# A change to a kernel

A Trainium2 kernel in raw Bass. Each change is traced through the code before it is run; then its result is given, and at the end why.

## The inputs

From the reference program:

~~~python
D_MODEL = 1024
BATCH = 1
SEQ = 512
DEPTH = 1
EPS = 1e-6
CHUNK = 128
SSD_INNER = D_MODEL
SSD_HEADDIM = 64
SSD_HEADS = SSD_INNER // SSD_HEADDIM
SSD_GROUPS = 2
SSD_STATE = 128
SSD_CONV = 4
SSD_CONV_DIM = SSD_INNER + 2 * SSD_GROUPS * SSD_STATE
LRU_WIDTH = D_MODEL
LRU_BLOCKS = 4
LRU_BLOCK = LRU_WIDTH // LRU_BLOCKS
LRU_CONV = 4
LRU_C = 8.0
RET_HEADS = 4
RET_QK_DIM = D_MODEL // (2 * RET_HEADS)
RET_V_DIM = D_MODEL // RET_HEADS
RET_WIDTH = RET_HEADS * RET_V_DIM
ROPE_BASE = 10000.0
FFN_DIM = 3 * D_MODEL
FFN_CONV = 3
N_BRANCHES = 3
IN_SPLITS = (SSD_INNER, SSD_CONV_DIM, SSD_HEADS, LRU_WIDTH, LRU_WIDTH,
             RET_HEADS * RET_QK_DIM, RET_HEADS * RET_QK_DIM, RET_WIDTH, RET_WIDTH,
             N_BRANCHES * D_MODEL)
IN_PROJ_DIM = sum(IN_SPLITS)
DEPTH_2 = 2
N_A_LAYERS = DEPTH_2 // 2
N_B_LAYERS = DEPTH_2 - N_A_LAYERS
D_FF = 2816
FFN_HALF = 0.5
MEM_TOKENS = 256
MEM_HEADS = 4
MEM_HEAD_DIM = 64
MEM_WIDTH = MEM_HEADS * MEM_HEAD_DIM
def setup_inputs(seed=0):
    out = dict(first_inputs(seed))
    for name, value in second_inputs(seed + 1).items():
        if name != "x":
            out[name + "_2"] = value
    return out
def setup_inputs(seed=0):
    import zlib
    import numpy as np
    out = dict(_drawn_inputs(seed))
    spreads = {}
    factors = {'ssd_conv_b': 2.708,
     'ssd_norm': 3.94,
     'lru_b_a': 8.0,
     'lru_b_i': 8.0,
     'norm_ffn': 2.726,
     'ffn_conv_b': 3.8,
     'mem_norm_g_2': 8.0,
     'g_mem_q_2': 8.0,
     'g_mem_k_2': 8.0,
     'g_q_lora_2': 8.0,
     'g_q_nope_2': 8.0,
     'g_q_rope_2': 8.0,
     'kv_norm_g_2': 8.0,
     'g_ckv_2': 8.0,
     'g_k_nope_2': 8.0,
     'g_k_rope_2': 8.0}
    for name, (base, spread) in spreads.items():
        noise = np.random.default_rng([zlib.crc32(name.encode()), seed]).standard_normal(out[name].shape)
        drawn = base * np.exp(spread * noise) if base else spread * noise
        out[name] = __import__('jax').numpy.asarray(drawn.astype(out[name].dtype))
    for name, factor in factors.items():
        out[name] = (out[name] * factor).astype(out[name].dtype)
    return out
~~~

## The kernel

This version passes the check below. Parts that the changes do not touch are left out, as marked.

~~~python
from contextlib import ExitStack
import numpy as np
import concourse.bass as bass
from concourse import mybir
F32 = mybir.dt.float32
F32R = mybir.dt.float32r
I32 = mybir.dt.int32
ALU = mybir.AluOpType
ACT = mybir.ActivationFunctionType
AX = mybir.AxisListType
P = 128
S = 512
D = 1024
DT = D // P
CH = S // P
EPS = 1e-6
KB = 8
RAW, HL = 4, 2
BANKS = 4
AUX = 4
SSD_HEADS, SSD_P, SSD_GROUPS = 16, 64, 2
XBC = 12
LRU_BLOCKS, LRU_C = 4, 8.0
RET_HEADS, RET_DK = 4, 128
# ... lines 25 to 47 left out
        self.n, self.t, self.s, self.panels, self.tiles, self.units = n, t, s, panels, tiles, units
def schedule():
    out, n, t, s = {}, 0, 0, 0
    for name, panels, tiles, units in STAGES:
# ... lines 52 to 54 left out
ST, PANELS = schedule()
# ... lines 56 to 60 left out
def split_count(n):
    return sum(split_by_pool(m) == split_by_pool(n) for m in range(n + 1))
# ... lines 63 to 77 left out
    for rooted, (name, tiles, dim, cols, by_scalar, slots) in enumerate(SMALL_NORMS):
        n = SmallNorm()
        n.tiles, n.dim, n.cols, n.by_scalar, n.heads = tiles, dim, cols, by_scalar, P // dim if dim < P else 1
# ... lines 81 to 113 left out
        self.heads, self.chunks, self.u0, self.t0, self.width, self.scale = heads, chunks, u0, t0, width, scale
# ... lines 115 to 130 left out
        self.sem, self.n, self.reg = sem, 0, None
# ... lines 132 to 141 left out
def build(nc, A, out):
    with ExitStack() as ctx:
        def sb(stack, name, shape, dt=F32):
            return stack.enter_context(nc.sbuf_tensor(name, shape, dt))
        def sem(name):
            return ctx.enter_context(nc.semaphore(name))
# ... lines 148 to 150 left out
        h_hi = sb(ctx, "h_hi", [P, DT, S], F32R)
        h_lo = sb(ctx, "h_lo", [P, DT, S], F32R)
        x = sb(ctx, "x", [P, DT, S])
        stage = sb(ctx, "stage", [P, 2, S])
        tmp = sb(ctx, "tmp", [P, 4, S])
# ... lines 156 to 163 left out
        with ExitStack() as one:
            with ExitStack() as r1:
                xb = sb(r1, "xb", [P, DT, S])
                xb_hi = sb(r1, "xb_hi", [P, DT, S], F32R)
                xb_lo = sb(r1, "xb_lo", [P, DT, S], F32R)
# ... lines 169 to 186 left out
            with ExitStack() as r2:
                br_hi = sb(r2, "br_hi", [P, DT, S], F32R)
                br_lo = sb(r2, "br_lo", [P, DT, S], F32R)
                with ExitStack() as r3:
                    sg = sb(r3, "sg", [P, DT, S])
# ... lines 192 to 241 left out
        ps = ctx.enter_context(nc.psum_tensor("ps", [P, 8, S], F32))
# ... lines 243 to 245 left out
        half_rate, neg_rate, half_bias = small[:, 0:8], small[:, 64:72], (small[:, 48:56], small[:, 56:64])
# ... lines 247 to 249 left out
        states = [[tmp[:, 0], tmp[:, 1]], [tmp[:, 2], tmp[:, 3]], [spare[:, 0], spare[:, 1]]]
# ... lines 251 to 255 left out
        cq_hi, cq_lo = h_hi[:, 0:3], h_lo[:, 0:3]
# ... lines 257 to 261 left out
            def __getitem__(self, at):
                return self.first[:, at[1]] if at[1] < H2 else self.last[:, at[1] - H2]
        gain_loaded = sem("gain_loaded")
# ... lines 265 to 270 stand in the diff
        x_again = [sem(f"x_again{k}") for k in range(DT)]
        side_loaded = sem("side_loaded")
        out_stored = sem("out_stored")
# ... lines 274 to 277 left out
        panel_done = sem("panel_done")
        drained = sem("drained")
        posted = sem("posted")
        conv_done = sem("conv_done")
# ... lines 282 to 331 left out
        mem_att = [
            Attention(mem_sems, MEM_HEADS, 2, 0, 0, all_keys, MEM_D ** -0.5, True, probs, p_tok, (ps[:, 5], ps[:, 6]),
# ... lines 334 to 340 left out
        mla_first = Attention(mla_sems, BESIDE, 1, 0, 0, causal_keys, QK_DIM ** -0.5, False, probs, p_tok,
                              (ps[:, 5], ps[:, 6]), (ps[:, 7],), (ps[:, 4],), 1, 144, lambda t: (h_hi[:, t], h_lo[:, t]))
        mla_rest = Attention(mla_sems, MLA_HEADS - BESIDE, 1, BESIDE * CH, BESIDE, causal_keys, QK_DIM ** -0.5, False, probs,
                             p_tok, (ps[:, 5], ps[:, 6], ps[:, 2], ps[:, 3]), (ps[:, 7], ps[:, 1]),
                             (ps[:, 0], ps[:, 4]), 2, 144, lambda t: (h_hi[:, BESIDE + t], h_lo[:, BESIDE + t]))
        assert mla_first.n == mem_att[1].n
        UNITS = [(of_mla, u) for u in range(mla_first.n) for of_mla in (False, True)]
        TAIL = 7
        IDENT, ONES = mat["ident"], mat["ones"]
        eps_col = small[:, 160:161]
# ... lines 351 to 356 stand in the diff
        GATES = {"f1_in": 12, "s0a_in": 36, "s0b_in": 58, "s1a_in0": 80, "s1a_in": 84, "s1b_in": 102}
        EARLY = {"s0a_in": 3}
        def repeat(eng, name, group, body, steps=None, peel=False, cut=None):
            times = ST[name].tiles // group
            tail = int(ST[name].n + ST[name].panels == PANELS)
# ... lines 362 to 381 left out
        def lo_of(n):
            return lo_by_pool if split_by_pool(n) else lo_ready
        block = ctx.enter_context(nc.Block())
        @block.sync
        def _(sp):
# ... lines 387 to 397 left out
            def load(n, i=None):
                sp.wait_ge(lo_of(n), at(split_count(n), i, RAW))
                src = wst[n + RAW] if i is None else wst[bass.ds(i * RAW + (n + RAW), 1)].rearrange("a p n -> (a p) n")
                sp.dma_start(raw[:, n % RAW], src).then_inc(w_loaded[n % RAW], 16)
# ... lines 402 to 412 left out
        def _(pool):
# ... lines 414 to 426 left out
            pool.wait_ge(posted, ST["br0"].s + 8)
            pool.dma_start(rope_r[:], A["rope_r"]).then_inc(side_loaded, 16)
            pool.wait_ge(side_loaded, 16)
            pool.dma_start(tmp[:], A["ret_decay"]).then_inc(side_loaded, 16)
            pool.wait_ge(side_loaded, 32)
            split_run("retention")
            for c in range(DT):
                pool.wait_ge(posted, ST["br2"].s + c + 1)
                k = c // 2 + RET_HEADS * (c % 2)
                pool.dma_start(x_in[:, k], A["x"][:, k]).then_inc(x_again[k], 16)
            pool.wait_ge(posted, ST["s0a_out"].s + 8)
# ... lines 438 to 441 left out
            pool.wait_ge(posted, ST["s1a_out"].s + 8)
# ... lines 443 to 448 left out
            for t in range(DT):
                pool.wait_ge(posted, last.s + t + 1)
# ... lines 451 to 453 left out
        def _(pe):
# ... lines 455 to 457 left out
            late = [0]
            def three(dst, hi_w, lo_w, hi_x, lo_x, first, last):
                nc.tensor.matmul(dst, hi_w, hi_x, start=first, stop=False)
                nc.tensor.matmul(dst, hi_w, lo_x, start=False, stop=False)
                return nc.tensor.matmul(dst, lo_w, hi_x, start=False, stop=last)
            def blocks(n, k):
                sl = slice(k * P, (k + 1) * P)
                return w_hi[:, n % HL, sl], w_lo[:, n % HL, sl]
            def bank_free(t, i=None, step=0):
                if t >= BANKS:
                    pe.wait_ge(drained, at(t - BANKS + 1, i, step))
            def tile_part(n, t, hi, lo, part, parts, ktiles, i=None, nstep=0, tstep=0, ready=None, cols=S, more=None,
                          between=None):
                pe.wait_ge(lo_of(n), at(split_count(n), i, nstep))
                if part == 0:
                    bank_free(t, i, tstep)
                ks = range(part * KB, min(part * KB + KB, ktiles))
                for k in ks:
                    if between and k == between[0]:
                        between[1]()
                    if ready:
                        pe.wait_ge(ready[0], ready[1](k))
                    if more and more[1](k):
                        pe.wait_ge(more[0], more[1](k))
                    mm = three(bank(t)[:, 0:cols], *blocks(n, k - part * KB), hi[:, k], lo[:, k],
                               k == 0, k == ktiles - 1)
                mm.then_inc(panel_done, 1)
            def gemm(name, hi, lo, ready=None, ktiles=KB, groups=None, after_first=None, more=None,
                     between=None):
                st, parts = ST[name], -(-ktiles // KB)
                def body(i, o):
                    first = i is not None or o == 0
                    for b in range(4):
                        for part in range(parts):
                            start = first and b == 0
                            tile_part(st.n + (4 * o + b) * parts + part, st.t + 4 * o + b, hi, lo, part, parts, ktiles,
                                      i, 4 * parts, 4, ready if start else None, more=more if start else None,
                                      between=between if start else None)
                        if after_first and i is None and o == b == 0:
                            after_first()
                if groups is None:
                    repeat(pe, name, 4, body, peel=after_first is not None)
                for o in groups or ():
                    body(None, o)
            def h_tile(k):
                return hs[0] - DT + k + 1
            def norm_sum(ready, value, cols=S, tiles=DT):
# ... lines 505 to 507 left out
                nc.tensor.matmul(ps[:, AUX, 0:cols], ONES, acc[:, 0:cols], start=True, stop=True).then_inc(ss_done, 1)
                norms[0] += 1
                hs[0] += tiles
            def late_sum(two=False):
                late[0] += DT
                norm_sum(tile_squared, late[0], tiles=0)
                if two:
                    nc.tensor.matmul(ps[:, AUX + 1], ONES, spare[:, 0], start=True, stop=True).then_inc(ss_done, 1)
# ... lines 516 to 538 left out
            def spread_norms(*names):
                for name in names:
# ... lines 541 to 543 left out
                    for c in range(n.cols // P):
                        for head in range(n.heads):
                            rows = slice(P // n.heads * head, P // n.heads * (head + 1))
# ... lines 547 to 567 left out
            def att_start(a, score, tiles):
                pe.wait_ge(aux_used, aux[0])
                pe.wait_ge(rms_done, norms[0])
                pe.wait_ge(drained, tiles)
# ... lines 572 to 595 left out
            def first_sum():
                pe.wait_ge(ones_loaded, 16)
                pe.wait_ge(squares_summed, 1)
                nc.tensor.matmul(ps[:, AUX], ONES, x_squares[0], start=True, stop=True).then_inc(ss_done, 1)
                norms[0] += 1
                hs[0] += DT
            st = ST["lru_x"]
            for j in range(DT):
                tile_part(st.n + j, st.t + j, u_hi, u_lo, 0, 1, KB, ready=(u_ready, lambda k: k + 1) if j == 0 else None,
                          between=(4, first_sum) if j == 2 else None)
            gemm("gate1", h_hi, h_lo, (h_ready, h_tile))
            st, conv0 = ST["lru"], 0
            pe.wait_ge(const_loaded, 32)
            for b in range(LRU_BLOCKS):
                n, t = st.n + 3 * b, st.t + 6 * b
# ... lines 611 to 623 stand in the diff
                st = ST["br1"]
                for j in range(first, last):
                    tile_part(st.n + j, st.t + j, br_hi, br_lo, 0, 1, KB,
                              ready=(posted, lambda k: ST["lru"].s + k + 1) if j == 0 else None)
# ... lines 628 to 670 left out
            def spread(hd):
                if hd >= 2:
                    pe.wait_ge(grown_done, hd - 1)
                sel = ident_r[0:16, hd:hd + 1].to_broadcast([16, P])
                dst = ps[:, 4 + hd % 2]
                nc.tensor.matmul(dst, sel, acs_hi[:], start=True, stop=False)
                nc.tensor.matmul(dst, sel, acs_lo[:], start=False, stop=True).then_inc(bcast_done, 1)
            def y_diag(hd):
                t, rows, feats = y_tile(hd // 2), slice(SSD_P * (hd % 2), SSD_P * (hd % 2) + SSD_P), slice(SSD_P * hd, SSD_P * hd + SSD_P)
                if hd % 2 == 0:
                    bank_free(t)
                pe.wait_ge(m_ready, hd + 1)
                for c in range(CH):
                    mm = nc.tensor.matmul(bank(t)[rows, P * c:P * c + P], xs_tok[:, c, feats],
                                          decay[:, hd % 4, P * c:P * c + P], start=True, stop=True)
                mm.then_inc(y_done, 1)
            def chunk_state(g, c, b):
                k = (CH - 1) * g + c
                pe.wait_ge(weighed, g + 1)
                if k >= 2:
# ... lines 691 to 719 stand in the diff
                if p:
                    y_carried(p - 1)
            y_carried(DT - 1)
            gemm("z", h_hi, h_lo, groups=(0, 1))
            gemm("v", h_hi, h_lo, groups=[0])
            norm_sum(posted, ST["z"].s + 8)
            gemm("v", h_hi, h_lo, groups=[1])
            gemm("br0", br_hi, br_lo, (h_ready, h_tile))
            gemm("qk", h_hi, h_lo)
            for j in range(DT):
                tile_part(ST["g"].n + j, ST["g"].t + j, h_hi, h_lo, 0, 1, KB)
                dst = aux_tile()
                pe.wait_ge(drained, ST["qk"].t + j + 1)
                nc.tensor.matmul(dst, mat["pair_turn"], qk[:, j], start=True, stop=True).then_inc(aux_done, 1)
                dst = aux_tile()
                pe.wait_ge(drained, ST["v"].t + j + 1)
# ... lines 736 to 775 left out
            def memory_turned(drained_to, v_in):
                for j in range(2):
                    pe.wait_ge(drained, drained_to - 1 + j)
# ... lines 779 to 848 left out
            for g in range(3):
                n, t = st.n + g, st.t + 4 * g
                pe.wait_ge(lo_of(n), split_count(n))
# ... lines 852 to 856 left out
                mm.then_inc(panel_done, 1)
# ... lines 858 to 862 left out
            for hd in range(MLA_HEADS):
                t = ST["v_turned"].t + hd
                bank_free(t)
                pe.wait_ge(drained, ST["ukv"].t + 2 * hd + 2)
# ... lines 867 to 873 left out
            for g in range(5):
                n, t = st.n + g, st.t + 2 * g
                pe.wait_ge(lo_of(n), split_count(n))
# ... lines 877 to 880 left out
                mm.then_inc(panel_done, 1)
# ... lines 882 to 895 left out
            pe.wait_ge(drained, ST["wo1"].t)
# ... lines 897 to 931 left out
            ffn("s1b", new_x("wo1"), h=(h2_hi, h2_lo), mid=(Joined(mid_hi, h_hi), Joined(mid_lo, h_lo)))
        @block.scalar
        def _(act):
            norms, aux = [0], [0]
            def split(n, i=None, step=0):
                if n >= PANELS:
                    return
                r = n % RAW
                act.wait_ge(w_loaded[r], at(16 * (n // RAW + 1), i, 4 * step))
# ... lines 941 to 949 stand in the diff
                return stage[:, s % 2]
            def gemm(name, dst, func=ACT.Copy, parts=1, groups=None):
                st = ST[name]
                def body(i, o):
                    for b in range(4):
                        for part in range(parts):
                            n = st.n + (4 * o + b) * parts + part
                            split(n + 1, i, 4 * parts)
                        drain(n, st.t + 4 * o + b, dst(4 * o + b, i), i, 4 * parts, 4, func)
                if groups is None:
                    repeat(act, name, 4, body)
                for o in groups or ():
                    body(None, o)
            def to_stage(name):
                return lambda c, i: stage_slot(ST[name].s + c, i, 4)
            def to_pad(name):
                def room(c, i):
                    cv = CV[name] + c
                    if cv >= 2:
                        act.wait_ge(conv_done, at(cv - 1, i, 4))
# ... lines 970 to 976 left out
            def square(name, tile):
                n = NORM[name]
                nc.scalar.activation(tmp[:, n.slots[0], 0:n.cols], tile, ACT.Square).then_inc(act_squared, 1)
            def roots(*names):
                for name in names:
# ... lines 982 to 984 left out
                    nc.scalar.activation(small[:, n.stats], ps[:, AUX + (aux[0] - 1) % 4, 0:n.stats.stop - n.stats.start],
                                         ACT.Sqrt, bias=eps_col, scale=1.0 / n.dim).then_inc(small_rms, 1)
            def memory_root(r):
                aux[0] += 1
                act.wait_ge(aux_done, aux[0])
                nc.scalar.activation(r[:, 0:MEM], ps[:, AUX + (aux[0] - 1) % 4, 0:MEM], ACT.Sqrt, bias=eps_col,
                                     scale=1.0 / D).then_inc(mem_rms, 1)
            def att_copy(a, u):
                w, hd, q = a.width(u), u // a.per_head, P * a.chunks * (u % a.per_head)
                act.wait_ge(a.pt_done, a.u0 + u + 1)
                src = a.turned[u % len(a.turned)][:, 0:a.chunks * w]
                nc.scalar.activation(a.p_tok[:, hd % 2, 0:w // P, q:q + P * a.chunks],
                                     src.rearrange("p (c n) -> p c n", n=P * a.chunks), ACT.Copy).then_inc(a.pt_copied, 1)
            def att_unit(a, u):
# ... lines 999 to 1009 left out
                if u == a.n - 1:
                    for late in range(a.n - a.lag, a.n):
                        att_copy(a, late)
            split(0)
            for k in range(DT):
                act.wait_ge(x_loaded[k], 16)
                nc.scalar.activation(x_squares[k], x[:, k], ACT.Square).then_inc(act_squared, 1)
# ... lines 1017 to 1031 stand in the diff
            st = ST["lru"]
            split(st.n + 1)
            act.wait_ge(conv_done, DT)
            act.wait_ge(lam_ready, 1)
            for b in range(LRU_BLOCKS):
                n, t = st.n + 3 * b, st.t + 6 * b
                split(n + 2)
                for m in range(2):
                    j = 2 * b + m
# ... lines 1041 to 1047 stand in the diff
                    nc.scalar.activation(tmp[:, m], tmp[:, m], ACT.Tanh, bias=half_rate[:, j:j + 1],
                                         scale=half_rate[:, j:j + 1]).then_inc(lru_gate, 1)
                split(n + 3)
                for m in range(2):
# ... lines 1052 to 1058 stand in the diff
            pad_of = to_pad("xbc")
            def silu(c, i=None):
                act.wait_ge(conv_done, at(CV["xbc"] + c + 1, i, 4))
                tile = pick(xbc, c, i, 4)
                nc.scalar.activation(tile, tile, ACT.Silu).then_inc(act_done, 1)
            def xbc_body(i, o):
                for b in range(4):
                    c = 4 * o + b
                    split(st.n + c + 1, i, 4)
                    drain(st.n + c, st.t + c, pad_of(c, i), i, 4, 4)
                    if c >= 2:
                        silu(c - 2, i)
            repeat(act, "xbc", 4, xbc_body, peel=True)
            n, t = ST["dt"].n, ST["dt"].t
            split(n + 1)
# ... lines 1074 to 1082 stand in the diff
            act.wait_ge(aux_used, aux[0] - DT)
            nc.scalar.activation(tok[:, 2:4], tok[:, 2:4], ACT.Exp).then_inc(tail_done, 1)
            act.wait_ge(posted, ST["br1"].s + DT)
            def gate_out(j):
                drain(st.n + j, st.t + (j if j < 2 else 2 * j - 1), sg[:, j])
            def pair_out(p):
                dst = stage_slot(st.s + p)
                act.wait_ge(y_done, 2 * p + 2)
                nc.scalar.activation(dst, bank(st.t + (2 + 2 * p if p < DT - 2 else DT + p)), ACT.Copy).then_inc(drained, 1)
                if p + 2 < DT:
                    gate_out(p + 2)
# ... lines 1094 to 1096 left out
            for hd in range(SSD_HEADS):
# ... lines 1098 to 1100 left out
                for c in range(CH):
                    ins = nc.scalar.activation(decay[:, hd % 4, P * c:P * c + P], ps[:, 4 + hd % 2, P * c:P * c + P], ACT.Relu,
                                               bias=acs_tok[:, 16 * c + hd:16 * c + hd + 1], scale=-1.0)
                ins.then_inc(fall_ready, 1)
                act.wait_ge(fall_ready, hd + 1)
                nc.scalar.activation(decay[:, hd % 4], decay[:, hd % 4], ACT.Exp, scale=-1.0).then_inc(decay_done, 1)
                p, rows = hd // 2, slice(SSD_P * (hd % 2), SSD_P * (hd % 2) + SSD_P)
                if p >= 4:
                    act.wait_ge(posted, st.s + p - 3)
                nc.scalar.activation(grown[p % 4][rows, P:S], ps[rows, 4 + hd % 2, P:S], ACT.Exp).then_inc(grown_done, 1)
                if hd % 2 and hd // 2 < DT - 2:
                    split(st.n + hd // 2 + 3)
                elif hd % 2 == 0 and hd:
                    pair_out(hd // 2 - 1)
            pair_out(SSD_HEADS // 2 - 1)
            gemm("z", to_stage("z"), ACT.Silu)
            act.wait_ge(drained, st.t + st.tiles)
            for o in range(2):
                half = sg[:, 4 * o:4 * o + 4]
                if o == 0:
                    nc.scalar.activation(half, half, ACT.Sigmoid).then_inc(gate0_ready, 1)
                else:
                    root()
                gemm("v", lambda c, i: pick(sgl, c, i, 4), groups=[o])
                if o == 1:
                    nc.scalar.activation(half, half, ACT.Sigmoid).then_inc(gate0_ready, 1)
            gemm("br0", to_stage("br0"))
            gemm("qk", lambda c, i: pick(qk, c, i, 4))
            st = ST["g"]
            for j in range(DT):
# ... lines 1131 to 1133 left out
                drain(st.n + j, st.t + j, sgl[:, j], func=ACT.Silu)
            st = ST["ret_y"]
            for hd in range(RET_HEADS):
                split(st.n + 2 * hd + 1)
                for j in range(2):
# ... lines 1139 to 1141 left out
                    nc.scalar.activation(dst, bank(t), ACT.Copy).then_inc(drained, 1)
                for j in range(2):
                    k = 2 * hd + j
                    drain(st.n + k, st.t + 4 * hd + 2 + j, qk[:, hd + 4 * j], func=ACT.Sigmoid)
# ... lines 1146 to 1150 left out
            def gates(name, func, ready, first=None):
                st = ST[name]
                early = EARLY.get(name, 0)
                def body(i, o):
                    for pr in range(2):
# ... lines 1156 to 1162 left out
                        nc.scalar.activation(tmp[:, s % 2], tmp[:, s % 2], func).then_inc(act_done, 1)
                repeat(act, name, 4, body, peel=first is not None)
            gates("f1_in", ACT.Gelu_apprx_tanh,
                  lambda c, i: act.wait_ge(conv_done, at(CV["f1_in"] + c + 1, i, 2)), root)
            gemm("f1_out", to_stage("f1_out"), parts=3)
            def silus(name, first=None):
                gates(name, ACT.Silu, lambda c, i: act.wait_ge(drained, at(ST[name].t + 2 * c + 1, i, 4)), first)
# ... lines 1170 to 1185 left out
            def memory(l, k, v_in, behind=None):
                st = ST[f"mem{l}"]
                for j in range(4):
                    split(st.n + j + 1)
                    if j == 0:
                        act.wait_ge(drained, st.t)
                    drain(st.n + j, st.t + j, k[:, j] if j < 2 else v_in[:, j - 2], cols=MEM)
# ... lines 1193 to 1221 left out
            for g in range(3):
                split(st.n + g + 1)
                if g == 0:
                    act.wait_ge(drained, st.t)
                for m in range(4):
                    hd = 2 * g + m // 2
                    drain(st.n + g, st.t + 4 * g + m, (q_nope if m % 2 else k_nope)[:, hd])
# ... lines 1229 to 1245 left out
            act.wait_ge(drained, st.t - MLA_HEADS)
            squares_of(0)
            for hd in range(MLA_HEADS):
                act.wait_ge(v_turned, hd + 1)
                nc.scalar.activation(v_mla[:, :, P * hd:P * hd + P],
                                     bank(ST["v_turned"].t + hd).rearrange("p (c n) -> p c n", n=P), ACT.Copy)\
                    .then_inc(drained, 1)
            squares_of(1)
            for g in range(5):
                if g:
                    split(st.n + g + 1)
                for m in range(min(2, st.tiles - 2 * g)):
# ... lines 1258 to 1260 left out
                    drain(st.n + g, st.t + k, q_nope[:, k] if k < MLA_HEADS else q_rope[:, k - MLA_HEADS])
# ... lines 1262 to 1284 left out
        def _(dve):
# ... lines 1286 to 1288 left out
            def done(ins):
                steps.up(ins)
                dve.wait_ge(dve_step, steps.value())
            def split(n, i=None, step=0):
                if n >= PANELS or split_by_pool(n):
                    return
                dve.wait_ge(hi_ready, at(n + 1, i, step))
                v.tensor_tensor(w_lo[:, n % HL], raw[:, n % RAW], w_hi[:, n % HL].bitcast(F32), ALU.subtract)\
                    .then_inc(lo_ready, 1)
            def halves(hi, lo, src, sem=None):
                done(v.tensor_copy(hi, src))
                ins = v.tensor_tensor(lo, src, hi.bitcast(F32), ALU.subtract)
                if sem is None:
                    done(ins)
                else:
                    ins.then_inc(sem, 1)
# ... lines 1305 to 1320 left out
            def gemm(name, post, nsteps, parts=1, groups=None, before=None):
                st = ST[name]
                def body(i, o):
                    for b in range(4):
                        for part in range(parts):
                            split(st.n + (4 * o + b) * parts + part + 1, i, 4 * parts)
                        if post:
                            drained_tile(st.t + 4 * o + b, i, 4)
                            post(4 * o + b, i)
                        if before:
                            before(4 * o + b)
                if groups is None:
                    repeat(dve, name, 4, body, (steps, 4 * nsteps))
                for o in groups or ():
                    body(None, o)
# ... lines 1336 to 1349 left out
            def scaled(n, t, dst, i=None, step=0, scale=rstd[:]):
                dve.wait_ge(panel_done, at(n + 1, i, step))
                v.tensor_tensor(dst, bank(t), scale, ALU.mult).then_inc(drained, 1)
            def times_gain(hi, lo, src, gain, sem):
# ... lines 1354 to 1392 left out
            def squares(name, *tiles):
                n = NORM[name]
                for j, tile in enumerate(tiles):
                    v.tensor_tensor(tmp[:, n.slots[j], 0:n.cols], tile, tile, ALU.mult).then_inc(sq_ready, 1)
# ... lines 1397 to 1436 left out
            def residual(scale, name, gain, base=None, to=(h_hi, h_lo), old=None):
                st = ST[name]
                def post(c, i):
                    src = stage[:, (st.s + c) % 2]
# ... lines 1441 to 1447 left out
                    if gain is None:
                        ins.then_inc(posted, 1)
# ... lines 1450 to 1470 left out
            for k in range(1, DT):
                dve.wait_ge(act_squared, k + 1)
                ins = v.tensor_tensor(x_squares[0], x_squares[0], x_squares[k], ALU.add)
# ... lines 1474 to 1479 stand in the diff
            def lru_taps(c):
                src, dst = drained_to[c], xb[:, c]
                w = [vcol("lru_conv_w", 8 * k + c) for k in range(4)]
# ... lines 1483 to 1516 stand in the diff
            for g, name in enumerate(("lru_b_a", "lru_b_i")):
                v.tensor_scalar(half_bias[g], vec[:, VCOL[name]:VCOL[name] + 8], 0.5, None, ALU.mult)
            v.tensor_scalar(half_rate, neg, LRU_C / 4, None, ALU.mult)
            v.tensor_scalar(neg_rate, neg, -LRU_C / 2, None, ALU.mult).then_inc(lam_ready, 1)
            done(v.tensor_scalar(small[0:16, 9:10], small[0:16, 8:9], -1.0, None, ALU.mult))
            st, fall = ST["lru"], xb
# ... lines 1523 to 1563 left out
            def br1_tiles(first, last):
                st = ST["br1"]
                for c in range(first, last):
                    split(st.n + c + 1)
                    drained_tile(st.t + c)
                    v.tensor_tensor(x[:, c], sg[:, c], stage[:, (st.s + c) % 2], ALU.mult).then_inc(posted, 1)
# ... lines 1570 to 1573 left out
            for g in range(SSD_GROUPS):
                src = aux_tile()
                v.tensor_tensor(cb[:, g].rearrange("p (c n) -> p c n", n=P), src.rearrange("p (c n) -> p c n", n=P),
                                mat["upper"].unsqueeze(1).to_broadcast([P, CH, P]), ALU.mult).then_inc(aux_used, 1)
            for g in range(SSD_GROUPS):
                src = aux_tile()
                v.tensor_copy(b_tok[:, g], src[:, 0:(CH - 1) * P].rearrange("p (c n) -> p c n", n=P)).then_inc(aux_used, 1)
            src = aux_tile()
            done(v.tensor_copy(dt_tok, src[:, 0:64]))
            v.tensor_copy(acs_tok, src[:, 64:128]).then_inc(aux_used, 1)
            br1_tiles(3, 6)
            src = aux_tile()
            dve.wait_ge(aux_used, aux[0] - 1)
            done(v.tensor_copy(whole_chunk, src[:, 0:64]))
            v.tensor_tensor(tail, whole_chunk, acs_tok, ALU.subtract).then_inc(aux_used, 1)
            br1_tiles(6, 8)
            st = ST["ssd_y"]
            for j in range(DT):
                src = aux_tile()
# ... lines 1593 to 1606 left out
            def carry(g, c, b):
                dve.wait_ge(state_done, (CH - 1) * g + c + 1)
                if c == 0:
                    v.tensor_copy(states[0][g], ps[:, b]).then_inc(state_taken, 1)
                    return
                dve.wait_ge(state_taken, (CH - 1) * g + c)
                done(v.tensor_tensor(by_head(states[c][g]), by_head(states[c - 1][g]),
                                     per_head(whole_chunk[:, 16 * c + 8 * g:16 * c + 8 * g + 8]), ALU.mult))
                v.tensor_tensor(states[c][g], states[c][g], ps[:, b], ALU.add).then_inc(state_taken, 1)
            def pair_in(p):
# ... lines 1617 to 1623 stand in the diff
                v.tensor_tensor(y[:, P:S], y[:, P:S], late, ALU.add).then_inc(posted, 1)
            def masked(hd):
                dve.wait_ge(decay_done, hd + 1)
                v.tensor_tensor(decay[:, hd % 4], decay[:, hd % 4], cb[:, hd * SSD_GROUPS // SSD_HEADS], ALU.mult)\
# ... lines 1628 to 1630 left out
            carry(0, 0, 6)
            carry(0, 1, 7)
            masked(1)
            carry(0, 2, 6)
# ... lines 1635 to 1644 stand in the diff
            def gate_z(c, i):
                y = pick(xbc, c, i, 4)
                done(v.tensor_tensor(y, y, stage[:, (ST["z"].s + c) % 2], ALU.mult))
                square_sum(y, posted)
            def next_branch(name, split_out=False, gate=lambda c, i: pick(sg, c, i, 4)):
                def post(c, i):
                    part, m = tmp[:, 2 + c % 2], pick(x, c, i, 4)
                    done(v.tensor_tensor(part, gate(c, i), stage[:, (ST[name].s + c) % 2], ALU.mult))
                    ins = v.tensor_tensor(m, m, part, ALU.add)
# ... lines 1654 to 1656 left out
                    else:
                        ins.then_inc(posted, 1)
# ... lines 1659 to 1668 left out
            for j in range(DT):
                split(ST["g"].n + j + 1)
                turned = aux_tile()
                scale = 1.0 if j < RET_HEADS else RET_DK ** -0.5
# ... lines 1673 to 1675 left out
                v.tensor_tensor(q, q, turned, ALU.add).then_inc(aux_used, 1)
                src = aux_tile()
                v.tensor_copy(v_tok[:, :, P * j:P * j + P], src.rearrange("p (c n) -> p c n", n=P)).then_inc(aux_used, 1)
# ... lines 1679 to 1742 left out
            def unnormed(c, i):
# ... lines 1744 to 1749 left out
                v.tensor_tensor(spare[:, 0], spare[:, 0], z, ALU.add).then_inc(tile_squared, 1)
# ... lines 1751 to 1797 left out
            def memory_values(v_by_token):
                for j in range(2):
                    src = aux_tile()
# ... lines 1801 to 2069 left out
~~~

## The check

Each version is built for the chip and then run in the instruction-level simulator with its race detector on. The run must end, and the outputs must be finite and agree with the reference within bounds. A version can fail by a data race, a semaphore race, a deadlock, NaN or inf, wrong values, a read of memory that it has not written, or a refusal by the build. The simulator fills memory that was never written with NaN and refuses most reads of bytes that still belong to an earlier tile.

## Change 1, to the kernel above

~~~diff
--- before.py
+++ after.py
@@ -265,6 +265,8 @@
         ones_loaded = sem("ones_loaded")
         const_loaded = sem("const_loaded")
         u_ready = sem("u_ready")
+        taps_done = sem("taps_done")
+        xb_cast = sem("xb_cast")
         squares_summed = sem("squares_summed")
         x_loaded = [sem(f"x_loaded{k}") for k in range(DT)]
         w_loaded = [sem(f"w_loaded{r}") for r in range(RAW)]
@@ -351,6 +353,8 @@
         whole = [(5, 0), (6, 0), (7, 0), (6, WIDTH[1])]
         def bank(t):
             return ps[:, t % BANKS]
+        def lru_bank(b, m):
+            return ps[:, AUX + m] if m < 4 else ps[:, (2 * b + m) % BANKS]
         def vcol(name, c, i=None, step=0):
             return col(vec, VCOL[name] + c, i, step)
         CV = {"lru_x": 0, "xbc": 8, "f1_in": 20}
@@ -611,13 +615,18 @@
                 pe.wait_ge(lo_of(n), split_count(n))
                 pe.wait_ge(conv_done, conv0 + 2 * b + 2)
                 for m in range(4):
-                    bank_free(t + m)
+                    if b:
+                        pe.wait_ge(drained, t + m - 5)
                     for k in range(2):
-                        mm = three(bank(t + m), *blocks(n, 2 * m + k), xb_hi[:, 2 * b + k], xb_lo[:, 2 * b + k],
+                        mm = three(lru_bank(b, m), *blocks(n, 2 * m + k), xb_hi[:, 2 * b + k], xb_lo[:, 2 * b + k],
                                    k == 0, k == 1)
                 mm.then_inc(panel_done, 1)
                 for j in range(2):
-                    tile_part(n + 1 + j, t + 4 + j, h_hi, h_lo, 0, 1, KB)
+                    pe.wait_ge(lo_of(n + 1 + j), split_count(n + 1 + j))
+                    pe.wait_ge(drained, t + j - 7 if b >= 2 else st.t)
+                    for k in range(KB):
+                        mm = three(lru_bank(b, 4 + j), *blocks(n + 1 + j, k), h_hi[:, k], h_lo[:, k], k == 0, k == KB - 1)
+                    mm.then_inc(panel_done, 1)
             gemm("xbc", h_hi, h_lo)
             tile_part(ST["dt"].n, ST["dt"].t, h_hi, h_lo, 0, 1, KB)
             def br1_tiles(first, last):
@@ -691,29 +700,35 @@
                     pe.wait_ge(state_taken, k - 1 if g == 0 else k)
                 nc.tensor.matmul(ps[:, b], b_tok[:, g, c], xw_tok[:, c, S * g:S * g + S], start=True, stop=True)\
                     .then_inc(state_done, 1)
+            def carried_bank(p):
+                return 6 + p % 2 if p >= 4 else 6
             def y_carried(p):
                 g = p // 4
                 pe.wait_ge(state_taken, (CH - 1) * (g + 1))
-                if p:
+                if p >= 4:
+                    pe.wait_ge(posted, st.s + p - 1)
+                elif p:
                     pe.wait_ge(posted, st.s + p)
                 for c in range(1, CH):
-                    mm = nc.tensor.matmul(ps[:, 6, P * c:P * c + P], states[c - 1][g][:, P * (p % 4):P * (p % 4) + P],
+                    mm = nc.tensor.matmul(ps[:, carried_bank(p), P * c:P * c + P], states[c - 1][g][:, P * (p % 4):P * (p % 4) + P],
                                           xbc[:, 10 + g, P * c:P * c + P], start=True, stop=True)
                 mm.then_inc(carried, 1)
             spread(0)
             spread(1)
             chunk_state(0, 0, 6)
             chunk_state(0, 1, 7)
+            spread(2)
+            spread(3)
             for p in range(DT):
-                if p + 1 < DT:
-                    spread(2 * p + 2)
+                if p + 2 < DT:
+                    spread(2 * p + 4)
                 y_diag(2 * p)
                 if p == 0:
                     chunk_state(0, 2, 6)
                 if p + 2 < DT:
                     gate_tile(p + 2)
-                if p + 1 < DT:
-                    spread(2 * p + 3)
+                if p + 2 < DT:
+                    spread(2 * p + 5)
                 y_diag(2 * p + 1)
                 if 1 <= p <= 3:
                     chunk_state(1, p - 1, 7)
@@ -941,9 +956,10 @@
                 if n >= HL:
                     act.wait_ge(panel_done, at(n - HL + 1, i, step))
                 nc.scalar.activation(w_hi[:, n % HL], raw[:, r], ACT.Copy).then_inc(hi_ready, 1)
-            def drain(n, t, dst, i=None, step=0, tstep=0, func=ACT.Copy, rows=slice(0, P), cols=S, bias=0.0, scale=1.0):
+            def drain(n, t, dst, i=None, step=0, tstep=0, func=ACT.Copy, rows=slice(0, P), cols=S, bias=0.0, scale=1.0, src=None):
                 act.wait_ge(panel_done, at(n + 1, i, step))
-                nc.scalar.activation(dst, bank(t)[rows, 0:cols], func, bias=bias, scale=scale).then_inc(drained, 1)
+                src = bank(t) if src is None else src
+                nc.scalar.activation(dst, src[rows, 0:cols], func, bias=bias, scale=scale).then_inc(drained, 1)
             def stage_slot(s, i=None, step=0):
                 if s >= 2:
                     act.wait_ge(posted, at(s - 1, i, step))
@@ -1017,15 +1033,18 @@
             split(1)
             split(2)
             act.wait_ge(consts_ready, 1)
+            split(3)
             root()
             nc.scalar.activation(small[0:16, 8:9], vcol("ssd_a_log", 0)[0:16], ACT.Exp).then_inc(sp_exp, 1)
             act.wait_ge(sp_in, 1)
             nc.scalar.activation(small[:, 24:32], small[:, 24:32], ACT.Exp).then_inc(sp_exp, 1)
-            for n in range(2, ST["lru_x"].panels):
-                split(n + 1)
+            for n in range(4, ST["lru_x"].panels + 1):
+                split(n)
             st = ST["gate1"]
             for j in range(DT):
                 split(st.n + j + 1)
+                act.wait_ge(taps_done, j + 1)
+                nc.scalar.activation(xb_hi[:, j], xb[:, j], ACT.Copy).then_inc(xb_cast, 1)
                 if j == 0:
                     act.wait_ge(drained, st.t)
                 drain(st.n + j, st.t + j, sg[:, j], func=ACT.Sigmoid)
@@ -1041,7 +1060,8 @@
                     if b:
                         act.wait_ge(posted, st.s + 2 * b - 1 + m)
                     for g in range(2):
-                        drain(n, t + 2 * m + g, tmp[:, m + 2 * g], func=ACT.Tanh, bias=half_bias[g][:, j:j + 1], scale=0.5)
+                        drain(n, t + 2 * m + g, tmp[:, m + 2 * g], func=ACT.Tanh, bias=half_bias[g][:, j:j + 1], scale=0.5,
+                              src=lru_bank(b, 2 * m + g))
                     act.wait_ge(drained, t + 2 * m + 1)
                     nc.scalar.activation((acc, rstd)[m][:], tmp[:, m], ACT.Exp, bias=neg_rate[:, j:j + 1],
                                          scale=neg_rate[:, j:j + 1])
@@ -1052,7 +1072,8 @@
                     act.wait_ge(lru_gate, 4 * b + m + 1)
                     nc.scalar.activation(spare[:, m], tmp[:, m], ACT.Sqrt, scale=0.25).then_inc(lru_gate, 1)
                 for j in range(2):
-                    drain(n + 1 + j, t + 4 + j, stage_slot(st.s + 2 * b + j), func=ACT.Gelu_apprx_tanh)
+                    drain(n + 1 + j, t + 4 + j, stage_slot(st.s + 2 * b + j), func=ACT.Gelu_apprx_tanh,
+                          src=lru_bank(b, 4 + j))
                 if b + 1 < LRU_BLOCKS:
                     split(n + 4)
             st = ST["xbc"]
@@ -1074,9 +1095,14 @@
             silu(XBC - 2)
             silu(XBC - 1)
             drain(n, t, decay[0:16, 0], func=ACT.Identity, rows=slice(0, 16), bias=vcol("ssd_dt_bias", 0)[0:16])
+            split(n + 2)
             act.wait_ge(sp_in, 2)
             nc.scalar.activation(decay[0:16, 1], decay[0:16, 1], ACT.Exp).then_inc(sp_exp, 1)
-            gemm("br1", to_stage("br1"))
+            st = ST["br1"]
+            for j in range(DT):
+                if j:
+                    split(st.n + j + 1)
+                drain(st.n + j, st.t + j, stage_slot(st.s + j))
             st = ST["ssd_y"]
             aux[0] += 4 + 2 + DT
             split(st.n + 1)
@@ -1474,6 +1500,7 @@
                 if k < DT - 1:
                     done(ins)
             ins.then_inc(squares_summed, 1)
+            split(3)
             reciprocal_root()
             st = ST["lru_x"]
             drained_to = [acc[:], cpad[:, 0, 4:], cpad[:, 1, 4:], stage[:, 0], stage[:, 1], spare[:, 0], spare[:, 1], tmp[:, 0]]
@@ -1483,34 +1510,38 @@
                 done(v.tensor_scalar(dst, src, w[3], vcol("lru_conv_b", c), ALU.mult, ALU.add))
                 for back in range(1, 4):
                     later = dst[:, back:]
-                    done(v.scalar_tensor_tensor(out=later, in0=src[:, 0:S - back], scalar=w[3 - back], in1=later,
-                                                op0=ALU.mult, op1=ALU.add))
-            def lru_halves(c):
-                halves(xb_hi[:, c], xb_lo[:, c], xb[:, c], conv_done)
+                    ins = v.scalar_tensor_tensor(out=later, in0=src[:, 0:S - back], scalar=w[3 - back], in1=later,
+                                                 op0=ALU.mult, op1=ALU.add)
+                    if back < 3:
+                        done(ins)
+                ins.then_inc(taps_done, 1)
+            def lru_low(c):
+                dve.wait_ge(xb_cast, c + 1)
+                v.tensor_tensor(xb_lo[:, c], xb[:, c], xb_hi[:, c].bitcast(F32), ALU.subtract).then_inc(conv_done, 1)
             def mix_tile(k):
                 normalise(x, lambda k: vcol("norm_mix", k), h_hi, h_lo, (k,))
             for c in range(DT):
                 scaled(st.n + c, st.t + c, drained_to[c])
                 if c < 4:
                     mix_tile(2 * c)
-                elif c > 4:
-                    lru_halves(c - 5)
-                if c != 3:
-                    split(st.n + c + (3 if c < 3 else 2))
+                split(st.n + c + 4)
                 if c < 4:
                     mix_tile(2 * c + 1)
                 else:
                     dve.wait_ge(drained, st.t + c - 3)
                     lru_taps(c - 4)
+                    if c > 4:
+                        lru_low(c - 5)
             st = ST["gate1"]
-            for j in range(DT):
-                if j < 5:
-                    lru_halves(3 + j)
-                if j < DT - 1:
-                    split(st.n + j + 2)
+            for j in range(5):
                 if j < 4:
                     dve.wait_ge(drained, ST["lru_x"].t + 5 + j)
                     lru_taps(4 + j)
+                if j < 3:
+                    split(st.n + j + 4)
+                lru_low(3 + j)
+            for j in range(3, 5):
+                split(st.n + j + 4)
             dve.wait_ge(sp_exp, 2)
             log1p_twice(neg, z, w)
             done(v.scalar_tensor_tensor(out=neg, in0=lam, scalar=0.0, in1=neg, op0=ALU.max, op1=ALU.add))
@@ -1617,7 +1648,7 @@
                 y, late = xbc[:, p], grown[p % 4][:, P:S]
                 dve.wait_ge(carried, p + 1)
                 dve.wait_ge(grown_done, 2 * p + 2)
-                done(v.tensor_tensor(late, late, ps[:, 6, P:S], ALU.mult))
+                done(v.tensor_tensor(late, late, ps[:, 6 + p % 2 if p >= 4 else 6, P:S], ALU.mult))
                 drained_tile(st.t + (2 + 2 * p if p < DT - 2 else DT + p))
                 done(v.scalar_tensor_tensor(out=y, in0=y, scalar=vcol("ssd_d", p), in1=stage[:, (st.s + p) % 2],
                                             op0=ALU.mult, op1=ALU.add))
@@ -1635,10 +1666,11 @@
             weigh(1)
             for hd in range(2, SSD_HEADS):
                 masked(hd)
-                if hd % 2 == 0 and hd >= 4:
-                    if hd <= 8:
-                        carry(1, hd // 2 - 2, 7)
-                    pair_in(hd // 2 - 2)
+                if hd % 2 == 0 and 6 <= hd <= 10:
+                    carry(1, hd // 2 - 3, 7)
+                if hd % 2 == 0 and hd >= 6:
+                    pair_in(hd // 2 - 3)
+            pair_in(DT - 3)
             pair_in(DT - 2)
             pair_in(DT - 1)
             clear_acc()
~~~

### Trace

1. The hunks, in order.
 - New semaphores `taps_done`, `xb_cast`.
 - `lru_bank(b, m)`: banks 4..7 for gates, `(2*b+m) % 4` for the other two tiles.
 - PE lru: `bank_free` becomes explicit `drained` waits.
 - PE ssd_y: `carried_bank`, a looser `posted` wait for p >= 4, and spreads issued two pairs ahead.
 - ACT `drain` gains `src`.
 - ACT start: `split(3)` before `root()`, loop `range(4, 9)`; gate1 casts `xb_hi`.
 - ACT lru drains use `lru_bank`; dt and br1 splits are reordered.
 - DVE: `split(3)` early, `split(st.n + c + 4)`, `lru_low`, gate1 loop reshaped.
 - DVE `pair_in` reads the new bank; carries and pairs run one pair later.

2. Lru banks. The split and conv order puts lru_x at tiles 0..7, gate1 at 8..15, lru at 16..39. Gate reuse: at b = 1, t = 22, m = 0, PE waits `drained` >= 17, so tile 16 in bank 4 is drained. At b = 3, t = 34, m = 3, it waits 32, which covers tile 31 in bank 7. For b = 0, bank 4 was read by `root()`; DVE's normalisation follows that, and `conv_done` follows DVE, so PE is ordered.

3. The other two tiles: b = 0 uses banks 0,1 and b = 1 banks 2,3 after `drained` >= 16. For b = 2, `t + j - 7` is 21, 22, covering tiles 20, 21. For b = 3 it is 27, 28, covering 26, 27. Then xbc tile 40 takes bank 0 after `drained` >= 37, and tile 42 takes bank 2 after 39, covering tile 38. These reuses close. The drains name the same `lru_bank` as PE.

4. `xb_hi[:, j]` is written by ACT after `taps_done` >= j+1. DVE reads it after `xb_cast` >= c+1, then raises `conv_done`, which PE awaits. Dropping `done` on the last tap is covered: ACT waits on `taps_done`, and the subtraction waits on `xb_cast`, raised after that. Bytes are written before they are read.

5. DVE split numbering. The new calls give 3, then 4..11, then 12..14, then 15, 16; the old ones gave 3..9 and 10..16. The same panels are covered.

6. Does an early split wait on ACT work that waits on DVE? At c = 6 DVE runs scaled(6) and then `split(st.n + c + 4)`, panel 10, waiting `hi_ready` >= 11 unless the pool owns it. ACT issues `split(10)` at gate1 j = 1, after j = 0's `act.wait_ge(drained, st.t)`, which is `drained` >= 8. The eighth drain is DVE's scaled(7), at c = 7. If DVE owns panel 10, the two wait on each other. The body of `split_by_pool` is left out, so this is a cycle only on that condition.

7. Panels 3..9 in that scheme: `split(3)` on ACT needs `panel_done` >= 2, which needs neither the root nor a drain. `split(9)` at c = 5 needs `panel_done` >= 8; panel 7 needs `drained` >= 4, already met. Those close.

8. Now ssd_y on PE. `spread(hd)` holds `pe.wait_ge(grown_done, hd - 1)`. Before the loop come spread(0), (1), (2), (3). The last needs `grown_done` >= 2, which ACT raises with hd = 0 and 1; no `pair_out` stands before those. At p = 0, `spread(2 * p + 4)` is spread(4), needing `grown_done` >= 3. ACT raises the third at hd = 2, before its `pair_out`. That passes.

9. Then PE issues y_diag(0), chunk_state(0, 2, 6), gate_tile(2), and `spread(2 * p + 5)`, spread(5), needing `grown_done` >= 4. The fourth increment is ACT's grown activation at hd = 3. What stands before it on ACT? At hd = 2 the branch `elif hd % 2 == 0 and hd: pair_out(hd // 2 - 1)` runs pair_out(0), which holds `act.wait_ge(y_done, 2 * p + 2)`, so `y_done` >= 2.

10. Who raises `y_done` to 2? Each `y_diag` ends in one `mm.then_inc(y_done, 1)`. y_diag(0) gives 1, and y_diag(1) gives 2. PE issues y_diag(1) after spread(5). So PE waits in spread(5) for ACT's hd = 3, ACT waits in pair_out(0) for y_diag(1), and y_diag(1) sits behind spread(5). The Trainium skill (PSUM page) says ScalarE queues are strict FIFO and matmuls start and complete in program order; only LDWEIGHTS is pulled ahead. The explicit wait before the matmul keeps y_diag(1) behind it.

11. Could another line break the cycle? `grown_done` is raised, in the printed lines, only by the hd loop, and that line follows the waits. The old order had spread(3) before y_diag(1), needing only `grown_done` >= 2, which comes from hd 0 and 1. The new order raises the need by two heads past a `pair_out`. A middle trip p = 3 would repeat it: spread(11) needs `grown_done` >= 10, hd = 9, behind pair_out(3) at hd = 8, which needs `y_done` >= 8, meaning y_diag(7), again behind spread(11).

12. Carried banks. p = 3 uses bank 6; p = 4 also gives `6 + p % 2` = 6, yet waits only `posted` >= st.s + 3, that is pairs 0..2. pair_in(3) reads bank 6 after masked(12), while y_carried(4) follows y_diag(11), which needs masked(11). At first sight that leaves the overwrite unordered.

13. Correction to step 12: spread(15) also precedes y_carried(4), and its `grown_done` >= 14 lies behind pair_out(5), whose `stage_slot` waits `posted` >= st.s + 4, pair 3. That would order it, but only through a wait in the same kind of cycle as step 10, so the point is never reached.

14. Bank 7 at p = 5 follows `state_taken` >= 6, so chunk_state's bank is free. DVE's carry(1, k, 7) at hd 6, 8, 10 keeps the order of chunk states; `posted` stays in pair order.

15. Ranking: the cycle of steps 9 and 10 is certain on every schedule from the printed lines. The possible cycle in step 6 would come earlier but has the same class. Nothing before them shows a race or a wrong value. The forecast is a hang: PE in spread(5), ACT in pair_out(0).

Verdict before the run: it deadlocks (chance of passing: 3 in 100).

### Result

The version deadlocked.

~~~text
DeadlockException: Deadlock detected!
simulate(): machine quiescent with 18 timeline(s) still parked — deadlock:
  core 0 I-1094: parked on SemWait { wait: SyncWait { sync_type: semaphore, id: 131, ant_name: Some("lo_ready"), wait_mode: sem_ge_imm, wait_value: Some(11), wait_reg: None }, receive_overhead_ns: 12 }
  core 0 I-11613: parked on SemWait { wait: SyncWait { sync_type: semaphore, id: 134, ant_name: Some("drained"), wait_mode: sem_ge_imm, wait_value: Some(8), wait_reg: None }, receive_overhead_ns: 4 }
  core 0 I-14220: parked on SemWait { wait: SyncWait { sync_type: semaphore, id: 130, ant_name: Some("hi_ready"), wait_mode: sem_ge_imm, wait_value: Some(11), wait_reg: None }, receive_overhead_ns: 7 }
[cut]
~~~

## Trying a fix

Step 6's condition holds: DVE parks on `hi_ready` 11 in `split(10)`, ACT on `drained` 8, and PE on `lo_ready` 11. `scaled(7)` must precede that split and `lru_low(1)`, whose `xb_cast` 2 lies behind the same wait. Step 10's cycle also needs `spread(5)` after `y_diag(1)`.

~~~diff
--- before.py
+++ after.py
@@ -728,7 +728,7 @@
                 if p + 2 < DT:
                     gate_tile(p + 2)
+                y_diag(2 * p + 1)
                 if p + 2 < DT:
                     spread(2 * p + 5)
-                y_diag(2 * p + 1)
                 if 1 <= p <= 3:
                     chunk_state(1, p - 1, 7)
@@ -1522,5 +1522,6 @@
                 normalise(x, lambda k: vcol("norm_mix", k), h_hi, h_lo, (k,))
             for c in range(DT):
-                scaled(st.n + c, st.t + c, drained_to[c])
+                for k in range(c, DT if c == DT - 2 else min(c + 1, DT - 1)):
+                    scaled(st.n + k, st.t + k, drained_to[k])
                 if c < 4:
                     mix_tile(2 * c)
~~~

At c = 6 both last drains run before `split(10)`, so ACT passes `drained` 8 and supplies `hi_ready` 11 and `xb_cast` 2. Each odd spread now follows the `y_diag` that its `pair_out` awaits. `spread(15)` still precedes `y_carried(4)`, and through `pair_out(5)` it orders bank 6 after `pair_in(3)`. The earlier write of `tmp[:, 0]` and left-out waits in the head loop are the remaining risks. Chance of passing: 80 in 100.

The patched version passed the check.

The pass confirms that the lru_x loop and the head loop both end in the simulator; the patched version was not run on a chip. The patch cures the fault. It gives up part of the odd spreads' lead: `spread(2 * p + 5)` now follows `y_diag(2 * p + 1)`. No run tested that hunk alone. `y_carried(4)` is ordered, but not by its own wait: that `posted` wait omits pair 3, leaving bank 6 to the chain through `spread(15)`.

## Why change 1 failed

The rule comes from the code: two in-order queues stop when each waits for an increment that stands behind the other's wait. Before the change DVE reached `split(10)` only in its gate1 loop, after all eight lru_x drains, so the same ACT wait was harmless. A chip would hang too: the Trainium skill (PSUM page) calls the ScalarE and VectorE queues strict FIFO.

The trace in hindsight. Step 6 found the cycle that the run met, but step 15 ranked the later one of steps 9 and 10 above it. Step 15's forecast of the parked waits is therefore false: PE never reached `spread(5)`, nor ACT `pair_out(0)`. Step 6's condition rested on the left-out body of `split_by_pool`; the parked `lo_ready` wait settles it, since that semaphore counts DVE's panels alone and no queue can be past panel 10, so DVE owns panels 0 to 10. Step 6 also missed a second way into the same wait: `lru_low(1)`, likewise ahead of `scaled(7)`, needs the cast that ACT makes after it. Steps 9 to 11 recount correctly, but no run shows that deadlock alone; the patched version removes it. Step 13's point is reached there: `spread(15)` still comes before `y_carried(4)`, and the chain through pair_out(5) orders bank 6.

To carry over. When a change moves a wait for another engine's product earlier in an in-order queue, find the trip in which that engine produces it, and check that no wait before it needs something queued behind the moved wait.
